# A change to a kernel

A Trainium2 kernel in raw Bass. Each change is traced through the code before it is run; then its result is given, and at the end why.

## The inputs

From the reference program:

~~~python
D_MODEL = 1024
BATCH = 1
SEQ = 512
DEPTH = 1
H_A = 8
DQK_A = D_MODEL // 16
DV_A = D_MODEL // 8
QK_A = H_A * DQK_A
V_A = H_A * DV_A
CHUNK = 64
CONV_K = 4
H_B = 8
HD_B = D_MODEL // 8
W_B = H_B * HD_B
QBLK = 128
D_FF = 4 * D_MODEL
EPS = 1e-6
IN_SIZES = (QK_A, QK_A, V_A, V_A, H_A, H_A, W_B, W_B, W_B, D_MODEL, D_MODEL)
IN_COLS = sum(IN_SIZES)
N_MIXERS = 2
RMS_EPS = 1e-6
GN_EPS = 1e-6
NEG_INF = -1e30
NSA_HEADS = 16
NSA_HEAD_DIM = 64
NSA_KV_GROUPS = 4
NSA_Q_PER_GROUP = NSA_HEADS // NSA_KV_GROUPS
NSA_WIDTH = NSA_HEADS * NSA_HEAD_DIM
NSA_KV_WIDTH = NSA_KV_GROUPS * NSA_HEAD_DIM
CMP_BLOCK = 32
CMP_STRIDE = 16
CMP_HIDDEN = 256
SLC_BLOCK = 64
SLC_TOPN = 16
SLC_Q_BLOCK = 32
WIN_SIZE = 512
WIN_Q_BLOCK = 128
FORCED_SCORE = 1e3
NSA_PROJ = NSA_WIDTH + 6 * NSA_KV_WIDTH + 3 * NSA_HEADS + 3 * NSA_WIDTH
REL_BUCKETS = 32
REL_MAX_DIST = 128
RET_HEADS = 4
RET_QK_DIM = 256
RET_V_DIM = 512
RET_QK_WIDTH = RET_HEADS * RET_QK_DIM
RET_CHUNK = 128
def setup_inputs(seed=0):
    out = dict(first_inputs(seed))
    for name, value in second_inputs(seed + 1).items():
        if name != "x":
            out[name + "_2"] = value
    return out
def setup_inputs(seed=0):
    import zlib
    import numpy as np
    out = dict(_drawn_inputs(seed))
    spreads = {}
    factors = {'b_gate': 8.0, 'sb_q_norm_g': 3.121, 'sb_k_norm_g': 2.911, 'nsa_cmp_k_pos_2': 2.681}
    for name, (base, spread) in spreads.items():
        noise = np.random.default_rng([zlib.crc32(name.encode()), seed]).standard_normal(out[name].shape)
        drawn = base * np.exp(spread * noise) if base else spread * noise
        out[name] = __import__('jax').numpy.asarray(drawn.astype(out[name].dtype))
    for name, factor in factors.items():
        out[name] = (out[name] * factor).astype(out[name].dtype)
    return out
~~~

## The kernel

This version passes the check below. Parts that the changes do not touch are left out, as marked.

~~~python
from contextlib import ExitStack
import numpy as np
import concourse.bass as bass
from concourse import mybir
ALU = mybir.AluOpType
ACT = mybir.ActivationFunctionType
AX_X = mybir.AxisListType.X
F32 = mybir.dt.float32
F32R = mybir.dt.float32r
P = 128
S = 512
D = 1024
TB = S // P
KT = D // P
SLAB = 256
WIDE = 512
HALF_K = KT // 2
# ... lines 18 to 20 left out
EPS = 1e-6
HA = 8
# ... lines 23 to 25 left out
DFF = 4 * D
HN = 16
# ... lines 28 to 30 left out
CPAD = 32
CSTRIDE = 16
CLEN = 32
BUCKETS = 32
NEG = -1e30
QA, KA, VA, OA, IF = 0, 512, 1024, 2048, 3072
QB, KB, VB, GA, GB = 3088, 4112, 5136, 6160, 7184
NQ, NKC, NVC, NKS, NVS, NKW, NVW, NG, NZ = 0, 1024, 1280, 1536, 1792, 2048, 2304, 2560, 2608
CAUSAL_AT = (0, 512, 1024, 896)
CAUSAL_W = (512, 384, 256, 128)
CAUSAL = 1280
# ... lines 42 to 44 left out
V_MIX, V_MLP, V_PRE, V_MNORM, V_CONV, V_BGATE, V_POSK, V_POSV, V_QN, V_KN, V_ROWS = (
    0, 8, 16, 24, 32, 64, 80, 96, 112, 113, 114)
C_ID, C_TRI, C_NEG, C_MIN, C_STRIP, C_VALID, C_ALL = 0, 128, 256, 384, 512, 592, 596
# ... lines 48 to 57 stand in the diff
    c = np.zeros((P, C_ALL), np.float32)
# ... lines 59 to 69 left out
    half = BUCKETS // 2
# ... lines 71 to 76 left out
        self.eng, self.sem, self.n, self.shift = eng, sem, 0, 0
    def link(self, ins):
        ins.then_inc(self.sem, 1)
        self.n += 1
        self.eng.wait_ge(self.sem, self.n + self.shift)
def program(nc, a, out):
    with ExitStack() as ctx:
        def sem(name):
            return ctx.enter_context(nc.semaphore(name))
        base = -(-nc.sbuf_base // 64) * 64
        top = [base]
        def sb(name, shape, dt=F32, at=None):
            size = int(np.prod(shape[1:])) * 4
            if at is None:
                at = top[0]
                top[0] += -(-size // 32) * 32
                assert top[0] <= nc.sbuf_usable_end, (name, top[0])
            return nc.alloc_sbuf_tensor_at(name, shape, dt, offset=at)
        x_sb = sb("x_sb", [P, TB, D])
        act_hi = sb("act_hi", [P, KT, S], F32R)
        act_lo = sb("act_lo", [P, KT, S], F32R)
        w_raw = [sb(f"w_raw{i}", [P, KT, SLAB]) for i in range(2)]
        w_hi = [sb(f"w_hi{i}", [P, KT, SLAB], F32R) for i in range(2)]
        w_lo = [sb(f"w_lo{i}", [P, KT, SLAB], F32R) for i in range(2)]
        arena = top[0]
        K16 = 16384
# ... lines 103 to 108 stand in the diff
        q_b = sb("q_b", [P, HB, S], at=arena + 3 * K16)
# ... lines 110 to 117 left out
        t1 = arena + 5 * K16
# ... lines 119 to 121 left out
        rows = [sb(f"rows{i}", [HA, S], at=t1 + 7168 + 2048 * i) for i in range(4)]
# ... lines 123 to 161 left out
        y2 = sb("y2", [P, TB, D], at=arena)
# ... lines 163 to 172 stand in the diff
        ssq_y = sb("ssq_y", [P, TB, 4])
# ... lines 174 to 180 left out
        table = sb("table", [BUCKETS + 1, HN])
        w2k = sb("w2k", [P, 2, DH], at=arena + 5 * K16 + 8192)
        w2v = sb("w2v", [P, 2, DH], at=arena + 5 * K16 + 8704)
# ... lines 184 to 191 stand in the diff
        mn_q = sb("mn_q", [P, HA])
        half_bg = sb("half_bg", [P, HA])
        k_diag = sb("k_diag", [P, 2, 2, CPAD])
# ... lines 195 to 200 left out
        ps_g = ctx.enter_context(nc.psum_tensor("ps_g", [P, 2, 512], F32))
        ps_z = ctx.enter_context(nc.psum_tensor("ps_z", [P, 1536], F32))
        ps_t = ctx.enter_context(nc.psum_tensor("ps_t", [P, 1536], F32))
        ident = cst[:, C_ID:C_ID + P]
        def col(v, k):
            return vec[:, v + k:v + k + 1]
        def row_picker(i, rows_):
            at = C_STRIP + 39 - i
            return cst[:, at:at + rows_]
# ... lines 210 to 216 stand in the diff
        tile_ready = sem("tile_ready")
        half_done = sem("half_done")
        tile_free = [sem(f"tile_free{i}") for i in range(4)]
        ev_act = sem("ev_act")
        ev_dve = sem("ev_dve")
# ... lines 222 to 229 stand in the diff
        xn_ready = sem("xn_ready")
        norm_done = sem("norm_done")
        norm_hi = sem("norm_hi")
        norm_lo = sem("norm_lo")
# ... lines 234 to 282 left out
        nsa_in = sem("nsa_in")
        oh_mm = sem("oh_mm")
        oh_cp = sem("oh_cp")
        bias_out = sem("bias_out")
# ... lines 287 to 315 left out
        s_out = sem("s_out")
# ... lines 317 to 324 stand in the diff
                slabs.append((mat, row0, col0 + i * w, w, kind, i, None))
            return first
        def add_wide(kind, mat, col0, n, row0=0):
            first = len(slabs)
            for i in range(n):
# ... lines 330 to 343 stand in the diff
            add("up", a["w_up"], quarter * D, 4)
            for p in range(PRODUCTS):
                slabs.append((None, quarter, 0, WIDE, "down", p, None))
        N_NQ = add("nq", NW, NQ, 4)
# ... lines 348 to 358 left out
        N_NO = add_wide("no", a["nsa_w_out"], 0, 2)
        N_ALL = len(slabs)
        MLP_SLABS = 4 + PRODUCTS
        SB_CUT = 4
# ... lines 363 to 369 stand in the diff
            return slabs[n][3] // P if slabs[n][4] in FEATURE else TB
        def k_half(n):
            return slabs[n][6]
        def take(kind, bank=None):
# ... lines 374 to 400 left out
        tile_of[N_ALL] = len(kinds)
        raw_of, raw_before, raw_turn, raw_turns, last = {}, {}, {}, [0, 0], [None, None]
        for n in range(N_ALL):
            if slabs[n][4] == "down":
                if slabs[n][5] == M7:
                    raw_of[n] = raw_of[n - M7 - 2]
                    last[raw_of[n]] = n
# ... lines 408 to 414 stand in the diff
            act_count.append(act_count[-1] + BY_ACT.get(kind, 0))
# ... lines 416 to 427 left out
        def end_tile(n):
            return tile_of[n] + tiles_of(n)
        def bank(t):
            g = bank_of[t]
            return ps_g[:, g, :] if g < 2 else ps_z[:, (g - 2) * 512:(g - 1) * 512]
        def free(t):
            return tile_free[bank_of[t]]
        def wait_tile_free(eng, t):
            eng.wait_ge(free(t), turn_of[t] + 1)
# ... lines 437 to 460 left out
        def slab_view(buf, n):
            if k_half(n) is None and slabs[n][4] != "down":
                return buf[:, :, 0:slabs[n][3]]
            return buf[:].rearrange("p k n -> p (k n)").rearrange("p (k n) -> p k n", n=WIDE)
        def split_hi(act, n):
            if n >= N_ALL:
                return
            b = n % 2
            wait_raw(act, n)
            if n >= 2:
                wait_slab_used(act, n - 2)
            nc.scalar.activation(slab_view(w_hi[b], n), slab_view(raw(n), n), ACT.Copy).then_inc(hi_done, 1)
        def split_lo(dve, n):
            if n >= N_ALL:
                return
            b = n % 2
            dve.wait_ge(hi_done, n + 1)
            nc.vector.tensor_tensor(slab_view(w_lo[b], n), slab_view(raw(n), n),
                                    slab_view(w_hi[b], n).bitcast(F32), ALU.subtract).then_inc(lo_done, 1)
        def mm_tile(pe, n, i, hi=act_hi, lo=act_lo, ks=range(KT), activation_ready=None):
# ... lines 481 to 520 left out
        def mm_slab(pe, n, first_tile=None, hi=act_hi, lo=act_lo, activation_ready=None):
            for i in range(tiles_of(n)):
                if k_half(n) is None:
                    mm_tile(pe, n, i, hi, lo, activation_ready=activation_ready)
                else:
                    mm_half(pe, n, i, first_tile, hi, lo, activation_ready=activation_ready)
# ... lines 527 to 531 left out
        def feature_tiles(pe, n, src, block_ready, between=None, before=None, late=None):
# ... lines 533 to 556 left out
            for k in (0, 1):
                wait_bank(pe, t0 + k)
# ... lines 559 to 561 left out
            turn(TB - 1, range(KT))
# ... lines 563 to 569 stand in the diff
        def tile_done(eng, t):
            eng.wait_ge(tile_ready, t + 1)
        def after_act(eng, t, k):
            eng.wait_ge(ev_act, act_count[t] + k)
        def after_dve(eng, t, k):
            eng.wait_ge(ev_dve, dve_count[t] + k)
        def act_feature_tile(act, n, k, which, gain):
# ... lines 577 to 583 stand in the diff
        def dve_feature_tile(dve, n, k, which, gain):
            t = norm_tile_of[n] + k
# ... lines 586 to 592 stand in the diff
            else:
                ins = nc.vector.scalar_tensor_tensor(act_lo[:, k, :], src, col(gain, k), hi, ALU.mult,
                                                     ALU.subtract)
            ins.then_inc(free(t) if k < 2 else norm_lo, 1)
        def act_evacuate(act, n, i):
# ... lines 598 to 607 left out
                return
# ... lines 609 to 615 stand in the diff
            elif kind in ("oa", "ga"):
                bias = 0.0 if kind == "oa" else half_bg[:, f:f + 1]
                nc.scalar.activation(ev_t[:, g, :], ps_g[:, g, :], ACT.Tanh, bias=bias,
                                     scale=0.5).then_inc(ev_act, 1)
# ... lines 620 to 665 left out
        def dve_evacuate(dve, order, n, i):
# ... lines 667 to 672 left out
            if kind == "conv":
# ... lines 674 to 678 left out
                for back in (1, 2, 3):
                    w = col(V_CONV, 8 * (3 - back) + f)
                    ins = nc.vector.scalar_tensor_tensor(y[:, back:S], ps[:, 0:S - back], w,
                                                         y[:, back:S], ALU.mult, ALU.add)
                    if back < 3:
# ... lines 684 to 690 stand in the diff
                    .then_inc(done, 1)
# ... lines 692 to 750 left out
        def act_slab(act, n):
            split_hi(act, n + 1)
# ... lines 753 to 759 stand in the diff
            for p, (j0, j1) in enumerate(NORM_PARTS[which], parts_before(which)):
                for j in range(j0, j1):
                    block_there(j)
                    ins = nc.scalar.activation(xn[j][:], x_sb[:, j, :], ACT.Square,
                                               accum_out=ssq[:, which, j:j + 1])
                ins.then_inc(sq_done, 1)
                act.wait_ge(var_ready, p + 1)
                nc.scalar.activation(rstd[:, which, j0:j1], ssq[:, which, j0:j1],
                                     ACT.Sqrt).then_inc(std_ready, 1)
        def dve_rms(dve, order, which):
            parts, first = NORM_PARTS[which], parts_before(which)
            def mean_square(p):
                if p < len(parts):
                    dve.wait_ge(sq_done, first + p + 1)
                    v = ssq[:, which, parts[p][0]:parts[p][1]]
                    nc.vector.tensor_scalar(v, v, 1.0 / D, EPS, ALU.mult, ALU.add).then_inc(var_ready, 1)
            mean_square(0)
            for p, (j0, j1) in enumerate(parts):
                dve.wait_ge(std_ready, first + p + 1)
                r = rstd[:, which, j0:j1]
                order.link(nc.vector.reciprocal(r, r))
                for j in range(j0, j1):
                    nc.vector.tensor_scalar(xn[j][:], x_sb[:, j, :], rstd[:, which, j:j + 1], None,
# ... lines 783 to 788 stand in the diff
            return prod_count(q, p, i)
# ... lines 790 to 801 left out
        MIXED = ((mix1[:], (up_parts[0][0][:, :, HALF_S:S], up_parts[0][1][:, :, HALF_S:S])),
# ... lines 803 to 807 left out
        block = ctx.enter_context(nc.Block())
        @block.sync
        def _(sp):
            def load_slab(n):
                mat, row0, col0, w, _, _, kh = slabs[n]
# ... lines 813 to 835 stand in the diff
                if q == 0:
                    sp.wait_ge(tile_ready, tile_of[N_MLP] - 2)
                else:
                    last_split = {0: M6, 1: M4, 2: M5, 3: M3}[i]
                    sp.wait_ge(lo_done, N_MLP + MLP_SLABS * (q - 1) + 4 + last_split + 1)
# ... lines 841 to 874 left out
            for b in range(TB):
                sp.wait_ge(out_ready, b + 1)
                sp.dma_start(out_rows[:, b, :], xo[:, b, :]).then_inc(out_done, 16)
# ... lines 878 to 914 stand in the diff
                return nc.tensor.matmul(ps_t[at:at + HB, 1024:1536], row_picker(f // 2, HB), ev_t[:, f % 2, :],
                                        start=(f < 2), stop=(f >= 14), skip_group_check=True)
            for h in range(HA):
# ... lines 918 to 925 stand in the diff
                for b in range(TB):
# ... lines 927 to 930 left out
                mm.then_inc(a_scores, 1)
# ... lines 932 to 939 stand in the diff
                    at, w = CAUSAL_AT[b], CAUSAL_W[b]
# ... lines 941 to 1011 left out
            for n in range(N_GB, N_GB + 4):
# ... lines 1013 to 1019 stand in the diff
                up0 = tile_of[n - p - 4]
                pe.wait_ge(lo_done, n + 1)
                hi, lo = down_operand(p)
                wh, wl = slab_view(w_hi[n % 2], n), slab_view(w_lo[n % 2], n)
# ... lines 1024 to 1057 left out
                for p in range(PRODUCTS):
                    down_product(q, p)
# ... lines 1060 to 1066 stand in the diff
            def compress(which, w1):
                pe.wait_ge(cmp_ready, which + 1)
# ... lines 1069 to 1225 left out
            feature_tiles(pe, N_NO, lambda b: o_a[:, b, :],
                          lambda b: wait_tile_free(pe, tile_of[N_NO - 1] + b), before=N_NO - 1)
            for n in range(N_NO, N_NO + 4):
                mm_slab(pe, n, activation_ready=features_ready(pe, n, 3) if n == N_NO else None)
# ... lines 1230 to 1241 stand in the diff
                    act.wait_ge(ev_act, act_count[end_tile(N_QA + 3)])
                else:
                    act.wait_ge(a_scores, h)
                nc.scalar.copy(a_keys[half:half + 64, :], qk_a[half:half + 64, 4 + ft, :])
# ... lines 1246 to 1266 stand in the diff
                if f >= 2:
                    act.wait_ge(a_ssq, f // 2 + f % 2)
                src = q_b[:, f, :] if f < HB else k_b[:, f - HB, :]
                wait_tile_free(act, tile_of[N_QB] + f)
# ... lines 1271 to 1475 left out
            for n in range(N_NO, N_ALL):
                split_hi(act, n + 1)
                for i in range(0 if k_half(n) == 0 else tiles_of(n)):
                    act_evacuate(act, n, i)
                    if n == N_ALL - 1:
                        act.wait_ge(var_ready, parts_before(3) + i + 1)
                        r = rstd[:, 3, i:i + 1]
                        nc.scalar.activation(r, r, ACT.Sqrt).then_inc(std_ready, 1)
# ... lines 1484 to 1502 stand in the diff
                dve.wait_ge(a_qk_hi, h + 1)
                nc.vector.tensor_tensor(a_keys[other, :], qk_a[own, 4 + ft, :],
                                        a_keys[own, :].bitcast(F32), ALU.subtract)
                for to in (own, other):
# ... lines 1507 to 1538 stand in the diff
            for h in range(HA):
# ... lines 1540 to 1808 left out
        def _(pool):
            order = Order(pool, pool_order)
            def mask_diagonals(t, keep, blocks=range(TB)):
                for b in blocks:
                    d = t[:, CAUSAL_AT[b]:CAUSAL_AT[b] + P]
# ... lines 1814 to 1824 stand in the diff
            pool.dma_start(a["bias_rev"], bias_rev_sb[:].unsqueeze(1).broadcast_to([HN, COPIES, REV]))\
                .then_inc(bias_out, 16)
            pool.dma_start(a["bias_fwd"].rearrange("(c p) h -> p c h", p=P), bias_fwd_sb[:])\
                .then_inc(bias_out, 16)
# ... lines 1829 to 1913 left out
            def key_lo(c):
# ... lines 1915 to 1917 left out
                for to in (0, 64):
                    ins = nc.gpsimd.tensor_tensor(k_lo[c % 2][to:to + 64, :], keys[half:half + 64, g // 2, :],
# ... lines 1920 to 1932 left out
            for u in range(30):
                if u % 4 == 2 and u < 29:
                    key_lo(u // 4 + 1)
# ... lines 1936 to 1950 stand in the diff
    def bring(name, arr):
        arrays[f"in_{name}"] = arr
# ... lines 1953 to 1958 stand in the diff
    bring("table", np.ascontiguousarray(np.concatenate([table, np.full((1, HN), NEG, table.dtype)])))
# ... lines 1960 to 1973 left out
~~~

## The check

Each version is built for the chip and then run in the instruction-level simulator with its race detector on. The run must end, and the outputs must be finite and agree with the reference within bounds. A version can fail by a data race, a semaphore race, a deadlock, NaN or inf, wrong values, a read of memory that it has not written, or a refusal by the build. The simulator fills memory that was never written with NaN and refuses most reads of bytes that still belong to an earlier tile.

## Change 1, to the kernel above

~~~diff
--- before.py
+++ after.py
@@ -48,10 +48,35 @@
 REV = S + P
 COPIES = 16
 OH_REV, OH_W = 1024, 1024 + REV
-VEC_PARTS = (("mix_g", (V_MIX, 8)), ("mlp_g", (V_MLP, 8)), ("pre_g", (V_PRE, 8)),
-             ("mnorm_g", (V_MNORM, 8)), ("conv_w", (V_CONV, 32)), ("b_gate", (V_BGATE, 16)),
-             ("pos_k", (V_POSK, 16)), ("pos_v", (V_POSV, 16)), ("qn_g", (V_QN, 1)), ("kn_g", (V_KN, 1)))
-SYNC_VECS = 5
+VECTORS = ("mix_g", "mlp_g", "pre_g", "mnorm_g", "conv_w", "b_gate", "pos_k", "pos_v", "qn_g", "kn_g")
+def mixer_slabs():
+    plan = []
+    def add(kind, col0, n, w=SLAB):
+        plan.extend((kind, 0, col0 + i * w, w, i, None) for i in range(n))
+    def add_wide(kind, col0, s0, n):
+        plan.extend((kind, half * HALF_K * P, col0 + i * WIDE, WIDE, i, half)
+                    for i in range(s0, s0 + n) for half in range(2))
+    add_wide("va", VA, 0, 1)
+    add("if", IF, 1, P)
+    add("conv", QA, 4)
+    add_wide("va", VA, 1, 1)
+    add("qb", QB, 8)
+    add_wide("vb", VB, 0, 2)
+    add("oa", OA, 4)
+    add("ga", GA, 4)
+    add("gb", GB, 4)
+    return plan
+def mixer_tiles(w_in):
+    plan = mixer_slabs()
+    tiles = np.zeros((len(plan), P, KT * SLAB), np.float32)
+    for n, (kind, row0, col0, w, _, half) in enumerate(plan):
+        rows = D if half is None else HALF_K * P
+        block = w_in[row0:row0 + rows, col0:col0 + w]
+        if kind == "if":
+            block = np.concatenate([block[:, 0:32], w_in[:, col0 + HA:col0 + HA + w - 32]], axis=1)
+        block = block.reshape(rows // P, P, w).transpose(1, 0, 2).reshape(P, -1)
+        tiles[n, :, 0:block.shape[1]] = block
+    return tiles
 def constants():
     j = np.arange(P)[:, None]
     s = np.arange(P)[None, :]
@@ -103,6 +128,8 @@
         top[0] += 6 * K16
         xn = [sb(f"xn{b}", [P, D], at=arena + 2 * K16 + 4096 * b if b < 3
                  else arena + 5 * K16) for b in range(TB)]
+        x_t = sb("x_t", [P, KT, S], at=arena + 3 * K16)
+        rstd_diag = sb("rstd_diag", [P, TB, P], at=arena + 4 * K16 + 10240)
         qk_a = sb("qk_a", [P, 8, S], at=arena)
         v_a = sb("v_a", [P, TB, D], at=arena + K16)
         y_f = sb("y_f", [P, 8, S], at=arena + 2 * K16)
@@ -163,10 +190,9 @@
         gain_bc = sb("gain_bc", [P, D], at=arena + K16)
         xo = sb("xo", [P, TB, D], at=arena + 3 * K16)
         cst = sb("cst", [P, C_ALL])
-        vec_rows = sb("vec_rows", [V_ROWS, P])
         vec = sb("vec", [P, V_ROWS])
         bif = sb("bif", [32 + HA, 1])
-        ones_row = sb("ones_row", [HA, S], at=arena + 3 * K16)
+        ones_row = sb("ones_row", [HA, S], at=arena + 4 * K16 + 8192)
         u_col = sb("u_col", [P, TB, HA])
         ssq = sb("ssq", [P, 4, TB])
         rstd = sb("rstd", [P, 4, TB])
@@ -184,8 +210,8 @@
         hid_v = sb("hid_v", [P, 2, GN, 4, CPAD], at=arena + 5 * K16 + 10240)
         hid = sb("hid", [P, 2, GN * NCMP], at=arena + 5 * K16 + 9216)
         onehot = sb("onehot", [BUCKETS + 1, OH_W], at=t1 + 4096)
-        bias_rev_sb = sb("bias_rev_sb", [HN, 640], at=t1 + 4096 + 4 * OH_W)
-        bias_fwd_sb = sb("bias_fwd_sb", [P, 8, HN], at=t1 + 4096 + 4 * OH_W + 2560)
+        bias_rev_sb = sb("bias_rev_sb", [HN, 640], at=arena + 4 * K16 + 4096)
+        bias_fwd_sb = sb("bias_fwd_sb", [P, 8, HN], at=arena + 4 * K16 + 4096 + 2560)
         tri_r = sb("tri_r", [P, P], F32R)
         neg_r = sb("neg_r", [P, P], F32R)
         gq_s = sb("gq_s", [P, 1])
@@ -210,7 +236,19 @@
         const_in = sem("const_in")
         x_in = [sem(f"x_in{b}") for b in range(TB)]
         vec_in = sem("vec_in")
-        vec_in_pool = sem("vec_in_pool")
+        bif_in = sem("bif_in")
+        ones_set = sem("ones_set")
+        first_in = [sem(f"first_in{k}") for k in range(KT)]
+        first_hi = sem("first_hi")
+        first_lo = sem("first_lo")
+        first_w_hi = sem("first_w_hi")
+        first_w_lo = sem("first_w_lo")
+        first_used = sem("first_used")
+        diag_ready = sem("diag_ready")
+        rstd_spread = sem("rstd_spread")
+        scaled = sem("scaled")
+        scaled_hi = sem("scaled_hi")
+        scaled_lo = sem("scaled_lo")
         raw_landed = [sem(f"raw_landed{i}") for i in range(2)]
         hi_done = sem("hi_done")
         lo_done = sem("lo_done")
@@ -222,8 +260,6 @@
         act_order = sem("act_order")
         dve_order = sem("dve_order")
         pool_order = sem("pool_order")
-        vec_t = sem("vec_t")
-        vec_ready = sem("vec_ready")
         sq_done = sem("sq_done")
         var_ready = sem("var_ready")
         std_ready = sem("std_ready")
@@ -317,8 +353,8 @@
         gain_in = sem("gain_in")
         out_ready = sem("out_ready")
         out_done = sem("out_done")
-        W, NW = a["w_in"], a["nsa_w_in"]
-        slabs = []
+        W, NW = a["w_in_t"], a["nsa_w_in"]
+        slabs = [(W, row0, col0, w, kind, i, half) for kind, row0, col0, w, i, half in mixer_slabs()]
         def add(kind, mat, col0, n, row0=0, w=SLAB):
             first = len(slabs)
             for i in range(n):
@@ -330,14 +366,10 @@
                 for half in range(2):
                     slabs.append((mat, row0 + half * HALF_K * P, col0 + i * WIDE, WIDE, kind, i, half))
             return first
-        N_QA = add("conv", W, QA, 4)
-        N_IF = add("if", W, IF, 1, w=P)
-        N_VA = add_wide("va", W, VA, 2)
-        N_QB = add("qb", W, QB, 8)
-        N_VB = add_wide("vb", W, VB, 2)
-        N_OA = add("oa", W, OA, 4)
-        N_GA = add("ga", W, GA, 4)
-        N_GB = add("gb", W, GB, 4)
+        mixer_kinds = [slab[4] for slab in slabs]
+        N_VA, N_IF, N_QA, N_QB, N_VB, N_OA, N_GA, N_GB = (
+            mixer_kinds.index(kind) for kind in ("va", "if", "conv", "qb", "vb", "oa", "ga", "gb"))
+        N_VA2 = N_QA + 4
         N_WO = add_wide("wo", a["w_out"], 0, 2)
         N_MLP = len(slabs)
         for quarter in range(4):
@@ -363,7 +395,7 @@
         FEATURE = {"conv", "if", "ng", "qb", "oa", "ga", "gb", "up", "nq", "nkc", "nvc", "nks", "nkw"}
         BY_ACT = {"norm": 1, "conv": 1, "no": 1, "oa": 1, "ga": 1, "gb": 2, "up": 3, "nz": 1, "zw": 1}
         BY_DVE = {"gb": 1}
-        norm_before = {N_QA, N_MLP, N_NQ, N_NO}
+        norm_before = {N_MLP, N_NQ, N_NO}
         tile_of, norm_tile_of, half_of, kinds = {}, {}, {}, []
         bank_of, turn_of, taken = [], [], [0] * 4
         def tiles_of(n):
@@ -408,7 +440,7 @@
                 continue
             b = n % 2 if n < N_MLP else 1 - raw_of[before]
             raw_of[n], raw_before[n], last[b] = b, last[b], n
-            raw_turns[b] += 2 if n == N_IF else 1
+            raw_turns[b] += 0 if n < 2 else 1
             raw_turn[n], before = raw_turns[b], n
         act_count, dve_count = [0], [0]
         for kind in kinds:
@@ -563,7 +595,7 @@
         def features_ready(pe, n, which):
             def wait(k):
                 if k >= 2:
-                    pe.wait_ge(norm_lo, 6 * which + k - 1)
+                    pe.wait_ge(norm_lo, 6 * (which - 1) + k - 1)
                 elif k == 1:
                     wait_tile_free(pe, norm_tile_of[n] + 1)
             return wait
@@ -577,7 +609,7 @@
             if k < 2:
                 tile_done(act, norm_tile_of[n] + k)
             else:
-                act.wait_ge(norm_done, 6 * which + k - 1)
+                act.wait_ge(norm_done, 6 * (which - 1) + k - 1)
             scale = 1.0 if gain is None else col(gain, k)
             nc.scalar.activation(act_hi[:, k, :], feature_bank(n, k), ACT.Copy,
                                  scale=scale).then_inc(ev_act if k < 2 else norm_hi, 1)
@@ -586,7 +618,7 @@
             if k < 2:
                 after_act(dve, t, 1)
             else:
-                dve.wait_ge(norm_hi, 6 * which + k - 1)
+                dve.wait_ge(norm_hi, 6 * (which - 1) + k - 1)
             src, hi = feature_bank(n, k), act_hi[:, k, :].bitcast(F32)
             if gain is None:
                 ins = nc.vector.tensor_tensor(act_lo[:, k, :], src, hi, ALU.subtract)
@@ -609,7 +641,9 @@
             tile_done(act, t)
             if kind in ("va", "vb"):
                 dst = v_a if kind == "va" else v_b
-                nc.scalar.copy(dst[:, i, cols], bank(t)[:, 0:slabs[n][3]]).then_inc(done, 1)
+                scale = rstd[:, 0, i:i + 1] if n == N_VA + 1 else 1.0
+                nc.scalar.activation(dst[:, i, cols], bank(t)[:, 0:slabs[n][3]], ACT.Copy,
+                                     scale=scale).then_inc(done, 1)
             elif kind == "qb":
                 dst = q_b[:, f, :] if f < HB else k_b[:, f - HB, :]
                 nc.scalar.copy(dst, ps_g[:, g, :]).then_inc(done, 1)
@@ -684,7 +718,7 @@
                         order.link(ins)
                 ins.then_inc(done, 1)
             elif kind == "if":
-                dve.wait_ge(bias_out, 32)
+                dve.wait_ge(bif_in, 32)
                 tile_done(dve, t)
                 nc.vector.tensor_scalar(rows[3][:], ps[0:HA, :], bif[0:HA, :], None, ALU.add)
                 nc.vector.tensor_scalar(rows[2][:], ps[32:32 + HA, :], bif[32:32 + HA, :], None, ALU.add)\
@@ -753,7 +787,7 @@
             if k_half(n) != 0:
                 for i in range(tiles_of(n)):
                     act_evacuate(act, n, i)
-        NORM_PARTS = (((0, 1), (1, 3), (3, 4)), ((0, 3), (3, 4)), ((0, 3), (3, 4)))
+        NORM_PARTS = (((0, 4),), ((0, 3), (3, 4)), ((0, 3), (3, 4)))
         def parts_before(which):
             return sum(len(parts) for parts in NORM_PARTS[:which])
         def act_rms(act, which, block_there):
@@ -783,6 +817,24 @@
                                             ALU.mult).then_inc(xn_ready, 1)
                     if j == (j0 if which else j1 - 1):
                         mean_square(p + 1)
+        def first_piece(buf, k):
+            return slab_view(buf, N_VA)[:, k % HALF_K, :]
+        def first_w_done(k, part):
+            return (first_w_hi, hi_done)[k % HALF_K == HALF_K - 1] if part == 0 else \
+                (first_w_lo, lo_done)[k % HALF_K == HALF_K - 1]
+        def wait_first_w(eng, k, part):
+            count = 3 * (k // HALF_K) + k % HALF_K + 1
+            if k % HALF_K == HALF_K - 1:
+                eng.wait_ge((hi_done, lo_done)[part], k // HALF_K + 1)
+            else:
+                eng.wait_ge((first_w_hi, first_w_lo)[part], count)
+        def wait_first_used(eng, k):
+            if k < HALF_K:
+                eng.wait_ge(half_done, 1)
+            elif k < KT - 1:
+                eng.wait_ge(first_used, k - HALF_K + 1)
+            else:
+                eng.wait_ge(tile_ready, tile_of[N_IF])
         def prod_count(q, p, i):
             return 2 * (PRODUCTS * q + p) + i + 1
         def added(q, p, i):
@@ -813,23 +865,42 @@
                 b = raw_of[n]
                 if raw_before[n] is not None:
                     sp.wait_ge(lo_done, raw_before[n] + 1)
+                if mat is W:
+                    dst = slab_view(w_raw[b], n)
+                    src = W[n, :, 0:w * (KT if kh is None else HALF_K)].rearrange("p (k n) -> p k n", n=w)
+                    sp.dma_start(dst, src).then_inc(raw_landed[b], 16)
+                    return
                 if kh is not None:
                     src = mat[row0:row0 + HALF_K * P, col0:col0 + w].rearrange("(k p) n -> p k n", p=P)
                     sp.dma_start(slab_view(w_raw[b], n), src).then_inc(raw_landed[b], 16)
                     return
-                parts = ((0, 0, 32), (32, HA, w - 32)) if n == N_IF else ((0, 0, w),)
-                for at, skip, m in parts:
-                    src = mat[row0:row0 + D, col0 + skip:col0 + skip + m]
-                    sp.dma_start(w_raw[b][:, :, at:at + m], src.rearrange("(k p) n -> p k n", p=P))\
-                        .then_inc(raw_landed[b], 16)
+                src = mat[row0:row0 + D, col0:col0 + w]
+                sp.dma_start(w_raw[b][:, :, 0:w], src.rearrange("(k p) n -> p k n", p=P)).then_inc(raw_landed[b], 16)
             x_rows = a["x"].rearrange("(b p) n -> p b n", p=P)
-            for b in range(TB):
+            def load_first(k):
+                e, at = k // HALF_K, k % HALF_K * WIDE
+                sp.dma_start(x_t[:, k, :], a["x_t"][k]).then_inc(first_in[k], 16)
+                sp.dma_start(first_piece(w_raw[e], k), W[e, :, at:at + WIDE]).then_inc(first_in[k], 16)
+            def load_x(b):
                 sp.dma_start(x_sb[:, b, :], x_rows[:, b, :]).then_inc(x_in[b], 16)
-            for name, (r0, k) in VEC_PARTS[:SYNC_VECS]:
-                sp.dma_start(vec_rows[r0:r0 + k, :], a[name]).then_inc(vec_in, 16)
-            for n in range(N_MLP):
-                if n == 1:
-                    sp.wait_ge(raw_landed[0], 16)
+            load_first(0)
+            load_first(1)
+            load_first(2)
+            sp.wait_ge(first_in[0], 32)
+            load_first(3)
+            sp.wait_ge(first_in[1], 32)
+            load_x(0)
+            load_x(1)
+            sp.wait_ge(first_in[3], 32)
+            load_first(4)
+            sp.wait_ge(x_in[0], 16)
+            load_x(2)
+            load_x(3)
+            sp.wait_ge(first_in[4], 32)
+            sp.dma_start(cst[:], a["cst"]).then_inc(const_in, 16)
+            for k in range(5, KT):
+                load_first(k)
+            for n in range(2, N_MLP):
                 load_slab(n)
             down_rows = a["w_down"].rearrange("(q h k p) n -> p q h k n", h=2, k=HALF_K, p=P)
             def load_down(q, i):
@@ -878,37 +949,64 @@
             sp.wait_ge(out_done, 16 * TB)
         @block.tensor
         def _(pe):
-            def turn_vectors():
-                pe.wait_ge(vec_in, 16 * SYNC_VECS)
-                pe.wait_ge(vec_in_pool, 16 * (len(VEC_PARTS) - SYNC_VECS + 2))
-                nc.tensor.transpose(ps_g[:, 0, 0:V_ROWS], vec_rows[:], ident[0:V_ROWS, 0:V_ROWS])\
-                    .then_inc(vec_t, 1)
-                pe.wait_ge(vec_ready, 1)
-            feature_tiles(pe, N_QA, lambda b: xn[b], lambda b: pe.wait_ge(xn_ready, b + 1), turn_vectors)
+            def bias_rows():
+                pe.wait_ge(nsa_in, 32)
+                nc.tensor.matmul(ps_t[0:HN, 512:1024], table[:], onehot[:, OH_REV:OH_REV + 512],
+                                 start=True, stop=True)
+                nc.tensor.matmul(ps_t[0:HN, 1024:1152], table[:],
+                                 onehot[:, OH_REV + 512:OH_REV + 640], start=True, stop=True)
+                for c in range(8):
+                    mm = nc.tensor.matmul(ps_t[:, 1152 + HN * c:1152 + HN * (c + 1)],
+                                          onehot[:, c * P:(c + 1) * P], table[:], start=True,
+                                          stop=True)
+                mm.then_inc(oh_mm, 1)
+            def first_step(k):
+                e, t0, last = k // HALF_K, tile_of[N_VA], k == KT - 1
+                wh, wl = first_piece(w_hi[e], k), first_piece(w_lo[e], k)
+                def product(i, act, w, start=False, stop=False):
+                    return nc.tensor.matmul(bank(t0 + i), act[:, k, i * P:(i + 1) * P], w, start=start, stop=stop)
+                pe.wait_ge(first_hi, k + 1)
+                wait_first_w(pe, k, 0)
+                if last:
+                    pe.wait_ge(first_lo, k + 1)
+                    wait_first_w(pe, k, 1)
+                    for i in range(TB):
+                        product(i, act_hi, wh)
+                        product(i, act_lo, wh)
+                        product(i, act_hi, wl, stop=True).then_inc(tile_ready, 1)
+                    return
+                for i in range(TB):
+                    product(i, act_hi, wh, start=(k == 0))
+                pe.wait_ge(first_lo, k + 1)
+                for i in range(TB):
+                    product(i, act_lo, wh)
+                wait_first_w(pe, k, 1)
+                for i in range(TB):
+                    mm = product(i, act_hi, wl)
+                if k == HALF_K - 1:
+                    mm.then_inc(half_done, 1)
+                elif k >= HALF_K:
+                    mm.then_inc(first_used, 1)
+            for k in range(KT):
+                first_step(k)
+                if k == HALF_K:
+                    pe.wait_ge(diag_ready, 1)
+                    for b in range(TB):
+                        mm = nc.tensor.matmul(ps_t[:, b * P:(b + 1) * P], cst[:, C_NEG:C_NEG + P],
+                                              rstd_diag[:, b, :], start=True, stop=True)
+                    mm.then_inc(rstd_spread, 1)
+            bias_rows()
+            mm_tile(pe, N_IF, 0, activation_ready=lambda k: pe.wait_ge(scaled_lo, k + 1))
             for n in range(N_QA, N_QA + 4):
-                mm_slab(pe, n, activation_ready=features_ready(pe, n, 0) if n == N_QA else None)
-                if n == N_QA:
-                    pe.wait_ge(nsa_in, 32)
-                    nc.tensor.matmul(ps_t[0:HN, 512:1024], table[:], onehot[:, OH_REV:OH_REV + 512],
-                                     start=True, stop=True)
-                    nc.tensor.matmul(ps_t[0:HN, 1024:1152], table[:],
-                                     onehot[:, OH_REV + 512:OH_REV + 640], start=True, stop=True)
-                    for c in range(8):
-                        mm = nc.tensor.matmul(ps_t[:, 1152 + HN * c:1152 + HN * (c + 1)],
-                                              onehot[:, c * P:(c + 1) * P], table[:], start=True,
-                                              stop=True)
-                    mm.then_inc(oh_mm, 1)
-            mm_slab(pe, N_IF)
-            mm_slab(pe, N_VA)
-            mm_slab(pe, N_VA + 1)
-            mm_slab(pe, N_VA + 2)
+                mm_slab(pe, n)
+            mm_slab(pe, N_VA2)
             pe.wait_ge(u_ready, 1)
             pe.wait_ge(oh_cp, 2)
             for b in range(TB):
                 mm = nc.tensor.transpose(ps_t[:, 1024 + b * HA:1024 + (b + 1) * HA],
                                          rows[3][:, b * P:(b + 1) * P], ident[0:HA, 0:HA])
             mm.then_inc(u_t, 1)
-            mm_slab(pe, N_VA + 3)
+            mm_slab(pe, N_VA2 + 1)
             def row_square(pe, f):
                 pe.wait_ge(b_sq, f + 1)
                 at = 64 + 32 * (f % 2)
@@ -918,8 +1016,8 @@
                 n = N_QB + h
                 if h == 0:
                     pe.wait_ge(u_col_ready, 1)
-                    wait_tile_free(pe, tile_of[N_VA + 3])
-                    wait_tile_free(pe, tile_of[N_VA + 3] + 1)
+                    wait_tile_free(pe, tile_of[N_VA2 + 1])
+                    wait_tile_free(pe, tile_of[N_VA2 + 1] + 1)
                 else:
                     pe.wait_ge(a_probs, h)
                 pe.wait_ge(a_qk, h + 1)
@@ -932,8 +1030,8 @@
                 mm_tile(pe, n, 0)
                 pe.wait_ge(a_probs, h + 1)
                 if h == 0:
-                    wait_tile_free(pe, end_tile(N_VA + 3) - 2)
-                    wait_tile_free(pe, end_tile(N_VA + 3) - 1)
+                    wait_tile_free(pe, end_tile(N_VA2 + 1) - 2)
+                    wait_tile_free(pe, end_tile(N_VA2 + 1) - 1)
                 else:
                     pe.wait_ge(a_num, h)
                 for b in range(TB):
@@ -1013,7 +1111,7 @@
                 mm_slab(pe, n)
             for n in range(N_WO, N_WO + 4):
                 mm_slab(pe, n, tile_of[N_GB] if n == N_WO else None, y_hi, y_lo)
-            feature_tiles(pe, N_MLP, lambda b: xn[b], lambda b: pe.wait_ge(xn_ready, TB + b + 1),
+            feature_tiles(pe, N_MLP, lambda b: xn[b], lambda b: pe.wait_ge(xn_ready, b + 1),
                           before=N_MLP - 1)
             def down_product(q, p):
                 n = N_MLP + MLP_SLABS * q + 4 + p
@@ -1060,7 +1158,7 @@
             def late_banks():
                 pe.wait_ge(prod_added, added(3, M4, 1))
             pe.wait_ge(prod_added, added(3, M3, 1))
-            feature_tiles(pe, N_NQ, lambda b: xn[b], lambda j: pe.wait_ge(xn_ready, 2 * TB + j + 1),
+            feature_tiles(pe, N_NQ, lambda b: xn[b], lambda j: pe.wait_ge(xn_ready, TB + j + 1),
                           late=late_banks)
             for n in range(N_NQ, N_KS + 1):
                 mm_slab(pe, n, activation_ready=features_ready(pe, n, 2) if n == N_NQ else None)
@@ -1230,12 +1328,47 @@
         @block.scalar
         def _(act):
             order = Order(act, act_order)
-            act.dma_start(cst[:], a["cst"]).then_inc(const_in, 16)
-            act_rms(act, 0, lambda b: act.wait_ge(x_in[b], 16))
-            split_hi(act, 0)
-            act.wait_ge(vec_ready, 1)
-            for k in range(KT):
-                act_feature_tile(act, N_QA, k, 0, V_MIX)
+            act.dma_start(vec[:], a["vec"]).then_inc(vec_in, 16)
+            act.wait_ge(ones_set, 1)
+            order.link(nc.scalar.activation(rstd[0:1, 3, 0:1], ones_row[0:1, 0:1], ACT.Sqrt))
+            def first_high(k):
+                act.wait_ge(first_in[k], 32)
+                nc.scalar.activation(act_hi[:, k, :], x_t[:, k, :], ACT.Copy, scale=col(V_MIX, k)).then_inc(first_hi, 1)
+                if k:
+                    nc.scalar.copy(first_piece(w_hi[k // HALF_K], k), first_piece(w_raw[k // HALF_K], k))\
+                        .then_inc(first_w_done(k, 0), 1)
+            def square_sum(b):
+                act.wait_ge(x_in[b], 16)
+                return nc.scalar.activation(xn[b][:], x_sb[:, b, :], ACT.Square, accum_out=ssq[:, 0, b:b + 1])
+            def scaled_high(k):
+                act.wait_ge(scaled, k + 1)
+                wait_first_used(act, k)
+                nc.scalar.copy(act_hi[:, k, :], x_t[:, k, :]).then_inc(scaled_hi, 1)
+            act.wait_ge(vec_in, 16)
+            for k in range(HALF_K):
+                first_high(k)
+            square_sum(0)
+            square_sum(1)
+            first_high(HALF_K)
+            square_sum(2)
+            square_sum(3).then_inc(sq_done, 1)
+            act.wait_ge(var_ready, 1)
+            nc.scalar.activation(rstd[:, 0, :], ssq[:, 0, :], ACT.Sqrt).then_inc(std_ready, 1)
+            for k in range(HALF_K + 1, KT):
+                first_high(k)
+            scaled_high(0)
+            scaled_high(1)
+            split_hi(act, N_IF)
+            for k in (2, 3, 4):
+                scaled_high(k)
+            act_evacuate(act, N_VA + 1, 2)
+            act_evacuate(act, N_VA + 1, 3)
+            scaled_high(5)
+            act_evacuate(act, N_VA + 1, 0)
+            scaled_high(6)
+            act_evacuate(act, N_VA + 1, 1)
+            scaled_high(7)
+            split_hi(act, N_QA)
             def a_hi(h):
                 half, ft = 64 * (h % 2), h // 2
                 if h == 0:
@@ -1246,21 +1379,18 @@
                 for to in (0, 64):
                     ins = nc.scalar.copy(a_q_hi[to:to + 64, :], qk_a[half:half + 64, ft, :])
                 ins.then_inc(a_qk_hi, 1)
-            for n in range(N_QA, N_QB):
-                if n != N_IF:
+            for n in range(N_IF, N_QB):
+                if n > N_IF:
                     split_hi(act, n + 1)
-                if n == N_VA:
+                if n == N_QA:
                     wait_tile_free(act, tile_of[N_IF])
                     order.link(nc.scalar.activation(rows[0][:], rows[2][:], ACT.Abs))
                     order.link(nc.scalar.activation(rows[0][:], rows[0][:], ACT.Exp, scale=-1.0))
                     nc.scalar.activation(rows[0][:], rows[0][:], ACT.Ln, bias=1.0).then_inc(gate_act, 1)
                 for i in range(0 if k_half(n) == 0 else tiles_of(n)):
-                    if n == N_IF - 1 and i == 1:
-                        split_hi(act, N_IF + 1)
                     act_evacuate(act, n, i)
-                if n == N_VA + 1:
+                if n == N_VA2:
                     a_hi(0)
-                if n == N_VA + 2:
                     act.wait_ge(gate_dve, 1)
                     nc.scalar.activation(rows[1][:], rows[1][:], ACT.Exp, scale=-1.0).then_inc(gate_act, 1)
             def square(f):
@@ -1484,19 +1614,58 @@
         @block.vector
         def _(dve):
             order = Order(dve, dve_order)
-            order.link(nc.vector.memset(ones_row[:], 1.0))
-            dve.wait_ge(const_in, 16)
-            dve_rms(dve, order, 0)
-            dve.wait_ge(vec_t, 1)
-            nc.vector.tensor_copy(vec[:], ps_g[:, 0, 0:V_ROWS]).then_inc(vec_ready, 1)
-            dve.wait_ge(vec_ready, 1)
+            nc.vector.memset(ones_row[:], 1.0).then_inc(ones_set, 1)
+            dve.wait_ge(ones_set, 1)
+            order.link(nc.vector.memset(k_diag[:], 0.0))
+            dve.wait_ge(vec_in, 16)
             order.link(nc.vector.tensor_scalar(gq_s[:], col(V_QN, 0), HD ** -0.5, None, ALU.mult))
-            order.link(nc.vector.memset(k_diag[:], 0.0))
             nc.vector.tensor_scalar(mn_q[:], vec[:, V_MNORM:V_MNORM + HA], 0.25, None, ALU.mult)
             order.link(nc.vector.tensor_scalar(half_bg[:], vec[:, V_BGATE:V_BGATE + HA], 0.5, None, ALU.mult))
-            split_lo(dve, 0)
+            def first_low(k):
+                e = k // HALF_K
+                dve.wait_ge(first_hi, k + 1)
+                nc.vector.scalar_tensor_tensor(act_lo[:, k, :], x_t[:, k, :], col(V_MIX, k),
+                                               act_hi[:, k, :].bitcast(F32), ALU.mult,
+                                               ALU.subtract).then_inc(first_lo, 1)
+                wait_first_w(dve, k, 0)
+                nc.vector.tensor_tensor(first_piece(w_lo[e], k), first_piece(w_raw[e], k),
+                                        first_piece(w_hi[e], k).bitcast(F32), ALU.subtract)\
+                    .then_inc(first_w_done(k, 1), 1)
+            def scale_x(k):
+                nc.vector.scalar_tensor_tensor(x_t[:, k, :], x_t[:, k, :], col(V_MIX, k), ps_t[:, 0:S], ALU.mult,
+                                               ALU.mult).then_inc(scaled, 1)
+            def scaled_low(k):
+                dve.wait_ge(scaled_hi, k + 1)
+                nc.vector.tensor_tensor(act_lo[:, k, :], x_t[:, k, :], act_hi[:, k, :].bitcast(F32),
+                                        ALU.subtract).then_inc(scaled_lo, 1)
+            dve.wait_ge(first_in[0], 32)
+            nc.vector.tensor_copy(first_piece(w_hi[0], 0), first_piece(w_raw[0], 0)).then_inc(first_w_hi, 1)
+            for k in range(HALF_K + 1):
+                first_low(k)
+            dve.wait_ge(sq_done, 1)
+            nc.vector.tensor_scalar(ssq[:, 0, :], ssq[:, 0, :], 1.0 / D, EPS, ALU.mult, ALU.add).then_inc(var_ready, 1)
+            dve.wait_ge(std_ready, 1)
+            order.link(nc.vector.reciprocal(rstd[:, 0, :], rstd[:, 0, :]))
+            dve.wait_ge(const_in, 16)
+            for b in range(TB):
+                ins = nc.vector.tensor_scalar(rstd_diag[:, b, :], ident, rstd[:, 0, b:b + 1], -1.0, ALU.mult, ALU.mult)
+            ins.then_inc(diag_ready, 1)
+            for k in range(HALF_K + 1, KT):
+                first_low(k)
+            dve.wait_ge(rstd_spread, 1)
+            scale_x(0)
+            scale_x(1)
             for k in range(KT):
-                dve_feature_tile(dve, N_QA, k, 0, V_MIX)
+                if k == 3:
+                    split_lo(dve, N_IF)
+                scaled_low(k)
+                if k + 2 < KT:
+                    scale_x(k + 2)
+            split_lo(dve, N_QA)
+            dve.wait_ge(oh_mm, 1)
+            nc.vector.tensor_copy(bias_rev_sb[:], ps_t[0:HN, 512:1152]).then_inc(oh_cp, 1)
+            nc.vector.tensor_copy(bias_fwd_sb[:], ps_t[:, 1152:1152 + 8 * HN]
+                                  .rearrange("p (c h) -> p c h", h=HN)).then_inc(oh_cp, 1)
             def a_lo(h):
                 half, ft = 64 * (h % 2), h // 2
                 own, other = slice(half, half + 64), slice(64 - half, 128 - half)
@@ -1507,32 +1676,29 @@
                     ins = nc.vector.tensor_tensor(a_q_lo[to, :], qk_a[own, ft, :],
                                                   a_q_hi[own, :].bitcast(F32), ALU.subtract)
                 ins.then_inc(a_qk, 1)
-            for n in range(N_QA, N_QB):
-                split_lo(dve, n + 1)
+            for n in range(N_IF, N_QB):
+                if n > N_IF:
+                    split_lo(dve, n + 1)
                 for i in range(0 if k_half(n) == 0 else tiles_of(n)):
                     dve_evacuate(dve, order, n, i)
                 if n == N_QA:
-                    dve.wait_ge(oh_mm, 1)
-                    nc.vector.tensor_copy(bias_rev_sb[:], ps_t[0:HN, 512:1152]).then_inc(oh_cp, 1)
-                    nc.vector.tensor_copy(bias_fwd_sb[:], ps_t[:, 1152:1152 + 8 * HN]
-                                          .rearrange("p (c h) -> p c h", h=HN)).then_inc(oh_cp, 1)
-                if n == N_VA:
                     wait_tile_free(dve, tile_of[N_IF])
                     dve.wait_ge(gate_act, 1)
                     order.link(nc.vector.tensor_scalar(rows[1][:], rows[2][:], 0.0, None, ALU.min))
                     order.link(nc.vector.tensor_tensor(rows[1][:], rows[1][:], rows[0][:], ALU.subtract))
                     order.link(nc.vector.tensor_tensor_scan(rows[2][:], ones_row[:], rows[1][:], 0.0,
                                                             ALU.mult, ALU.add))
+                if n == N_QA + 1:
                     nc.vector.tensor_tensor(rows[3][:], rows[3][:], rows[2][:], ALU.subtract)\
                         .then_inc(u_ready, 1)
                     dve.wait_ge(u_ready, 1)
                     order.link(nc.vector.tensor_tensor_scan(rows[0][:], rows[3][:], rows[3][:], 0.0,
                                                             ALU.max, ALU.max))
+                if n == N_QA + 2:
                     nc.vector.tensor_tensor(rows[1][:], rows[2][:], rows[0][:], ALU.add).then_inc(gate_dve, 1)
                     nc.vector.tensor_scalar(rows[0][:], rows[0][:], -1.0, None, ALU.mult).then_inc(gate_dve, 1)
-                if n == N_VA + 1:
+                if n == N_VA2:
                     a_lo(0)
-                if n == N_VA + 2:
                     dve.wait_ge(u_t, 1)
                     nc.vector.tensor_copy(u_col[:], ps_t[:, 1024:1024 + TB * HA]
                                           .rearrange("p (b h) -> p b h", h=HA)).then_inc(u_col_ready, 1)
@@ -1814,11 +1980,9 @@
                     ins = nc.gpsimd.affine_select(out=d, in_=d, compare_op=keep, fill=0.0, base=0,
                                                   pattern=[[1, P]], channel_multiplier=-1)
                 return ins
-            for name, (r0, k) in VEC_PARTS[SYNC_VECS:]:
-                pool.dma_start(vec_rows[r0:r0 + k, :], a[name]).then_inc(vec_in_pool, 16)
             for c in range(2):
-                pool.dma_start(bif[32 * c:32 * c + HA, :], a["b_if"][HA * c:HA * (c + 1), :])\
-                    .then_inc(vec_in_pool, 16)
+                pool.dma_start(bif[32 * c:32 * c + HA, :], a["b_if"][HA * c:HA * (c + 1), :]).then_inc(bif_in, 16)
+            pool.wait_ge(first_in[3], 32)
             pool.dma_start(table[:], a["table"]).then_inc(nsa_in, 16)
             pool.dma_start(onehot[:], a["onehot"]).then_inc(nsa_in, 16)
             pool.wait_ge(oh_cp, 2)
@@ -1936,15 +2100,18 @@
                 q_lo(u + 2)
                 load_bias(u + 2)
 DRAM = dict(
-    x=("x", (S, D)), w_in=("w_in", (D, 8208)), w_out=("w_out", (D, D)), w_up=("w_up", (D, DFF)),
+    x=("x", (S, D)), w_out=("w_out", (D, D)), w_up=("w_up", (D, DFF)),
     w_down=("w_down", (DFF, D)), nsa_w_in=("nsa_w_in_2", (D, 5680)), nsa_w_out=("nsa_w_out_2", (D, D)),
     nsa_cmp_k_w1=("nsa_cmp_k_w1_2", (2048, 256)), nsa_cmp_v_w1=("nsa_cmp_v_w1_2", (2048, 256)),
     nsa_cmp_k_w2=("nsa_cmp_k_w2_2", (256, DH)), nsa_cmp_v_w2=("nsa_cmp_v_w2_2", (256, DH)),
+    b_if=("b_if", (16, 1)),
+    post_gain=("post_norm_gain_2", (D,)),
+)
+VECTOR_ROWS = dict(
     mix_g=("norm_mix_g", (8, P)), mlp_g=("norm_mlp_g", (8, P)), pre_g=("pre_norm_gain_2", (8, P)),
     mnorm_g=("mlstm_norm_g", (8, P)), conv_w=("conv_w", (32, P)), b_gate=("b_gate", (16, P)),
     pos_k=("nsa_cmp_k_pos_2", (16, P)), pos_v=("nsa_cmp_v_pos_2", (16, P)),
-    qn_g=("sb_q_norm_g", (1, P)), kn_g=("sb_k_norm_g", (1, P)), b_if=("b_if", (16, 1)),
-    post_gain=("post_norm_gain_2", (D,)),
+    qn_g=("sb_q_norm_g", (1, P)), kn_g=("sb_k_norm_g", (1, P)),
 )
 def build(nc, inputs):
     arrays, aps = {}, {}
@@ -1953,6 +2120,10 @@
         aps[name] = nc.dram_tensor(f"in_{name}", arr.shape, F32, kind="ExternalInput").ap()
     for name, (key, shape) in DRAM.items():
         bring(name, np.ascontiguousarray(np.asarray(inputs[key]).reshape(shape)))
+    bring("w_in_t", mixer_tiles(np.asarray(inputs["w_in"]).reshape(D, 8208)))
+    bring("x_t", np.ascontiguousarray(np.asarray(inputs["x"]).reshape(S, KT, P).transpose(1, 2, 0)))
+    vectors = [np.asarray(inputs[key]).reshape(shape) for key, shape in (VECTOR_ROWS[v] for v in VECTORS)]
+    bring("vec", np.ascontiguousarray(np.concatenate(vectors).T))
     bring("cst", constants())
     bring("onehot", bucket_table())
     table = np.asarray(inputs["rel_bias_table_2"])
~~~

### Trace

1. The hunks in order.
- Constants: `VEC_PARTS` becomes `VECTORS`; `mixer_slabs`/`mixer_tiles` lay w_in out per slab, order va(0), if, conv, va(1), qb, vb, oa, ga, gb.
- SBUF: `x_t` at arena+3·K16, `rstd_diag` at arena+4·K16+10240, `ones_row` to arena+4·K16+8192, bias_rev/bias_fwd to arena+4·K16+4096, `vec_rows` dropped.
- Semaphores: `first_*`, `scaled*`, `diag_ready`, `rstd_spread`, `bif_in`, `ones_set`; `vec_t`, `vec_ready`, `vec_in_pool` dropped.
- Slab indices, `norm_before`, `raw_turns`, norm counts with `which - 1`.
- va eviction scaled by rstd; `if` waits `bif_in`.
- Queue bodies of sync, PE, ACT, DVE, Pool; DRAM inputs.

2. Slab numbers. va(1 wide) gives slabs 0,1; if=2; conv 3..6; va again 7,8; qb 9..16; vb 17..20. `N_VA`=0, `N_IF`=2, `N_QA`=3, `N_VA2`=7, `N_QB`=9. Widths: conv 4×256=1024 from QA, with QA and KA 512 each. va column i·512 for i=0,1. The old loop order for va was i, then half, and `add_wide("va", VA, 1, 1)` gives i=1, halves 0 and 1. Consistent.

3. SBUF overlap. x_t is 8·512·4=16384 bytes, exactly arena+3·K16..4·K16. xn[0..2] at 2·K16 + 12288 bytes; xn[3] at 5·K16..+4096. t1 = 5·K16. rows at t1+7168+2048i, ending t1+15360. onehot at t1+4096, 2688 floats if OH_W=1024+640=1664 → 6656 bytes, ending t1+10752. So onehot overlaps rows[0] (7168..9216) and rows[1] (9216..11264), rows 0..7. Is onehot read before rows[0] is written? The bias matmuls run before the `if` tile on PE; ACT writes rows[0] after `wait_tile_free(act, tile_of[N_IF])`, which follows the `if` tile and its DVE eviction; rows[2] at 11264 lies past 10752. PE order with matmul completion in program order covers it.
bias_rev at 4·K16+4096..+6656; bias_fwd 6656..+512=7168; ones_row 8192..10240; rstd_diag 10240..12288. Disjoint from each other. q_b at 3·K16, 16384 bytes, written from the first qb eviction, after x_t's last reads by `scaled_low`. k_b's address is left out, probably 4·K16; ones_row is last read at `n == N_QA` scan by the printed lines, bias out-DMAs start after oh_cp 2. Buffers at 4·K16 with later writers (k_b evictions from qb f>=8) come far later; DVE then waits for bias? `if` eviction formerly waited `bias_out` 32; that wait guarded rows over the bias buffers. The bias buffers no longer lie under rows, so the wait's purpose goes, but bias_fwd/rev must be read out before their new bytes are written again. What writes 4·K16+4096..7168 first? With left-out lines 110 to 117, k_b or other buffers there; not decidable from the print.

4. ev_t, y_f, v_a: v_a at K16..2·K16, written by va eviction. y_f at 2·K16 overlaps xn[0..2]. conv evictions write conv_t on DVE, which overlaps xn[3]; xn[b] written by ACT Square in `square_sum`, done before `sq_done`; DVE waited `sq_done`. square_sum(3) has the increment; ACT squares 0..2 precede it on the same in-order engine. Closed. rows vs xn[3] at 5·K16..+4096: onehot starts t1+4096, disjoint.

5. x_in: x_sb loads issue on SP; MLP's residual later reads it. Counts `x_in[b]` 16 fine.

6. First slabs. `load_first(k)` increments `first_in[k]` twice by 16: x_t part and weight part. Waits are 32. `slab_view(w_raw[e], 0)`: k_half 0, so view [P,4,512]; piece k%4. Source `W[e,:,at:at+512]`, at=(k%4)·512: matches the mixer_tiles layout. raw_of[0]=0, raw_of[1]=1. raw_turns unincremented for n<2, so slab 2 waits raw_landed[0]≥16: one DMA each. load_slab(2) waits `lo_done ≥ raw_before+1` = 1; load_slab(3) lo_done≥2.

7. hi_done counts. Pieces k%4==3 increment hi_done: k=3 gives 1, k=7 gives 2. Others increment first_w_hi: DVE does k=0 (count 1), ACT k=1,2 → 2,3; k=4,5,6 → 4,5,6. wait count 3·(k//4)+k%4+1: k=0→1, k=1→2, k=2→3, k=4→4, k=6→6. Question: DVE's k=0 increment and ACT's k=1 increment on one semaphore: can `first_w_hi ≥ 1` be met by the wrong one? ACT's k=1 copy runs after `first_in[1]`≥32 and first_high(1); DVE's k=0 copy waits only `first_in[0]`. Nothing orders ACT's increment for k=1 after DVE's k=0 increment. PE `wait_first_w(pe, 0, 0)` is `first_w_hi ≥ 1`; ACT could raise it to 1 while DVE's copy of piece 0 is still unfinished, if DVE were slow. DVE before the copy does memset ones, memset k_diag, waits `vec_in`, three small ops, waits first_in[0]. ACT does first_high(0), first_high(1) and the k=1 copy. No printed edge leads from DVE's copy to ACT's k=1 copy. PE would then read w_hi[0] piece 0 without the writer being ordered: the wait on 1 is satisfiable by either increment. 

8. Is there any hidden edge? ACT's `first_high(1)` waits `first_in[1]`, issued by SP without any DVE wait. `first_hi` has only ACT increments. ACT does wait `ones_set` 1, set by DVE's first memset, which precedes the copy. So two engines increment `first_w_hi` without ordering and PE waits for value 1. DVE itself waits ≥1 after its own copy; its wait in first_low(0) can also be met by either. The same semaphore value is ambiguous on every schedule as an ordering graph, whichever finishes first in time.

9. The remaining places. `first_lo`, `first_w_lo`, `scaled*` have one incrementer each. `wait_first_used`: k<4 half_done 1; k=4..6 first_used≥1..3; k=7 `tile_ready ≥ tile_of[N_IF]`. With tile_of[0]=0 and four va tiles, that is 4. Scaled act_lo k is written after scaled_hi, covered.
PSUM: rstd_spread writes ps_t 0:512 (one bank). bias_rows writes 512:1152 and 1152:1280; banks differ from scale_x's reads. C_NEG·diag(-rstd) presumably sums to a broadcast if C_NEG is all -1 entries; its fill is left out.
split_hi(N_IF), n=2, waits slab 0 used, which half_done or tile counts supply. va tile scaling uses i as token block with `rstd[:, 0, i:i+1]`; the second va group runs on scaled x, scale 1.0. Correct.
The eviction order 2,3,0,1 increments `done` per bank; free(t) is per bank.
`rstd[0:1,3,0:1]` written as a Sqrt warm-up, rewritten later. `ones_set` orders it.

10. Weighing. The values agree by count and layout wherever printed. The concern met first is `first_w_hi`: "nc.vector.tensor_copy(...).then_inc(first_w_hi, 1)" on DVE against ACT's `.then_inc(first_w_done(k, 0), 1)` for k=1, with PE and DVE waiting for 1. In time the DVE copy is likely to come first, but order by luck is not order. ACT's k=1 increment can satisfy PE's wait for 1, so a race detector is expected to flag it as a semaphore race, ahead of the data race on w_hi piece 0. A pass would require some edge from DVE's copy to ACT's k=1 copy, and no printed line gives one.

Verdict before the run: it fails with a semaphore race (chance of passing: 17 in 100).

### Result

The version failed with a semaphore race.

~~~text
SemaphoreRace: Activation (I-8151) increments semaphore 118:first_w_hi from 1 to 2 and is not ordered after DVE (I-10003)'s wait for it >= 1, which can be met by DVE (I-9999) (incremented it to 1) and also by this update: on hardware the wait may pass after either.
~~~

## Trying a fix

Step 7 found it. I-9999 is the DVE copy of piece 0; I-8151, incrementing from 1 to 2, is most likely ACT's k=1 copy; I-10003 is DVE's wait in `first_low(0)`. Piece 0 needs its own semaphore, leaving ACT sole incrementer of `first_w_hi`, its counts lowered by one.

~~~diff
--- before.py
+++ after.py
@@ -243,4 +243,5 @@
         first_lo = sem("first_lo")
         first_w_hi = sem("first_w_hi")
+        first_w_hi0 = sem("first_w_hi0")
         first_w_lo = sem("first_w_lo")
         first_used = sem("first_used")
@@ -824,6 +825,8 @@
                 (first_w_lo, lo_done)[k % HALF_K == HALF_K - 1]
         def wait_first_w(eng, k, part):
-            count = 3 * (k // HALF_K) + k % HALF_K + 1
-            if k % HALF_K == HALF_K - 1:
+            count = 3 * (k // HALF_K) + k % HALF_K + part
+            if k == 0 and part == 0:
+                eng.wait_ge(first_w_hi0, 1)
+            elif k % HALF_K == HALF_K - 1:
                 eng.wait_ge((hi_done, lo_done)[part], k // HALF_K + 1)
             else:
@@ -1640,5 +1643,5 @@
                                         ALU.subtract).then_inc(scaled_lo, 1)
             dve.wait_ge(first_in[0], 32)
-            nc.vector.tensor_copy(first_piece(w_hi[0], 0), first_piece(w_raw[0], 0)).then_inc(first_w_hi, 1)
+            nc.vector.tensor_copy(first_piece(w_hi[0], 0), first_piece(w_raw[0], 0)).then_inc(first_w_hi0, 1)
             for k in range(HALF_K + 1):
                 first_low(k)
~~~

Only DVE raises `first_w_hi0`, and both PE and DVE wait there for piece 0. ACT alone now raises `first_w_hi`, to 1, 2, 3, 4, 5 for k=1, 2, 4, 5, 6, which `+ part` gives; the low counts stay. One more semaphore is used. The main risk is a hidden second fault, such as the bias buffers being overwritten without the former `bias_out` wait. Chance of passing: 73 in 100.

The patched version passed the check.

The pass confirms that the split semaphores and the `+ part` counts close the race; the patched version was not run on a chip. It cures the fault: DVE still copies piece 0, and no overlap or part of the change is given up. The feared second fault on the bias buffers did not show. The printed lines show no other place to mend.

## Why change 1 failed

For a wait for at least a count, an uncounted increment is safe if it is ordered after the wait, or after the increments that the wait counted. This one was ordered after neither. It was ACT's piece 1 copy for certain, since ACT's first increment of the semaphore is that one. Before the change ACT alone made the high parts, in `split_hi`, so `hi_done` had one incrementer.

A chip could be harmed (not run). PE waits for the same value 1 before multiplying piece 0; if ACT's increment came first, PE could read `w_hi[0]` before DVE wrote it. DVE's own wait could pass early too. The Trainium skill's VectorE page says the drain does not make a same-engine read after write safe, but it measured stale reads between consecutive instructions and found that one intervening DVE instruction removed them; here the `scalar_tensor_tensor` of `first_low(0)` stands between the copy and the read.

The trace in hindsight. Step 7 decided it, and step 8 named DVE's own wait, the one in the message; both hold.

False: step 3's "2688 floats". `OH_REV, OH_W = 1024, 1024 + REV` with `REV = S + P` gives 1664 floats a row. The 6656 bytes and the end at t1+10752 that the step goes on to use are right, and so is the overlap it draws from them.

Step 3 on the bytes at arena+4·K16 and step 9 on `C_NEG` rested on left-out lines. The patched version touches neither, and its pass shows that in the simulator both did no harm and the other printed counts held.

To carry over. When a change splits one series of copies between two engines, check that each semaphore threshold can be reached only by the increments meant for it. Where an increment that a wait does not count can also meet that wait, and is ordered neither after the wait nor after the increments that it counts, order it, for example, or move it to another semaphore. The compute instructions of two engines may share a semaphore where every wait on it passes this check.
